# A change to a kernel

A Trainium2 kernel in raw Bass. Each change is traced through the code before it is run; then its result is given, and at the end why.

## The inputs

From the reference program:

~~~python
D_MODEL = 1024
BATCH = 1
SEQ = 512
DEPTH = 1
N_MIXERS = 3
NORM_EPS = 1e-6
RW_HEAD = 64
RW_HEADS = D_MODEL // RW_HEAD
RW_WIDTH = RW_HEADS * RW_HEAD
RW_DECAY_RANK = 64
RW_AAA_RANK = 64
RW_VRES_RANK = 32
RW_GN_EPS = 64e-5
SSD_EXPAND = 2
SSD_WIDTH = SSD_EXPAND * D_MODEL
SSD_HEAD = 64
SSD_HEADS = SSD_WIDTH // SSD_HEAD
SSD_GROUPS = 8
SSD_STATE = 128
SSD_CONV = 4
SSD_CHUNK = 128
SSD_CONV_DIM = SSD_WIDTH + 2 * SSD_GROUPS * SSD_STATE
SB_HEAD = 64
SB_HEADS = D_MODEL // SB_HEAD
SB_WIDTH = SB_HEADS * SB_HEAD
SB_BLOCK = 128
SB_SCALE = 1.0 / math.sqrt(SB_HEAD)
CTX_LEN = 256
GRID_W = 64
F_WIDTH = D_MODEL // 2
F_GROUPS = 4
F_GROUP_DIM = F_WIDTH // F_GROUPS
HEAD_DIM = 64
NA_WIDTH = D_MODEL - F_WIDTH
NA_HEADS = NA_WIDTH // HEAD_DIM
MIX_WIDTH = F_WIDTH + NA_WIDTH
IN_COLS = 2 * F_WIDTH + 4 * NA_WIDTH
WIN_ROWS_MAX = 8
WIN_COLS = 16
EPS = 1e-6
NEG_INF = -1e30
_drawn_inputs = setup_inputs
def setup_inputs(seed=0):
    out = dict(first_inputs(seed))
    for name, value in second_inputs(seed + 1).items():
        if name != "x":
            out[name + "_2"] = value
    return out
def setup_inputs(seed=0):
    import zlib
    import numpy as np
    out = dict(_drawn_inputs(seed))
    spreads = {}
    factors = {'l0_w_up': 5.234,
     'l0_k_k': 3.035,
     'l0_gn_b': 8.0,
     'norm_g_2': 7.303,
     'b_ada_2': 3.648,
     'q_norm_g_2': 8.0,
     'k_norm_g_2': 8.0,
     'rel_bias_2': 46.808}
    for name, (base, spread) in spreads.items():
        noise = np.random.default_rng([zlib.crc32(name.encode()), seed]).standard_normal(out[name].shape)
        drawn = base * np.exp(spread * noise) if base else spread * noise
        out[name] = __import__('jax').numpy.asarray(drawn.astype(out[name].dtype))
    for name, factor in factors.items():
        out[name] = (out[name] * factor).astype(out[name].dtype)
    return out
~~~

## The kernel

This version passes the check below. Parts that the changes do not touch are left out, as marked.

~~~python
import math
from contextlib import ExitStack
import numpy as np
import concourse.bass as bass
from concourse import mybir
T, D, P = 512, 1024, 128
KT, NT = D // P, T // P
PAIRS, HEADS, HD = 8, 16, 64
BLK = 16
LEVELS = 2
CH, NE = 64, T // 64
BATCHES, UNITS = 4, 16
ORDER = [(e, hb) for hb in range(2) for e in range(3)] + [(e, hb) for e in range(3, NE) for hb in range(2)]
GROUPS = len(ORDER)
PLACE = {eh: g for g, eh in enumerate(ORDER)}
DONE_BY = [max(PLACE[e, hb] for e in (2 * j, 2 * j + 1) for hb in range(2)) + 1 for j in range(NT)]
CTX, NAH, GW, GH = 256, 8, 64, 8
# ... lines 18 to 21 left out
RB = 15 * 31
RBW = 7 * 31 + 32
RBPAD = 8
CONST = {}
_at = 0
for _n, _w in [("ident", P), ("eps", 3), ("heads", P), ("gram", 2 * CH), ("level", LEVELS * CH // 2), ("ones", P), ("blocks", CH),
# ... lines 28 to 38 left out
def shape_constants():
    f = np.float32
    i, j = np.arange(P)[:, None], np.arange(P)[None, :]
    s, t = i % CH, j[:, 0:CH]
    strict, incl = (s < t).astype(f), (s <= t).astype(f)
    c = np.zeros((P, CONST_W), f)
    def put(name, a):
        at, w = CONST[name]
        c[:, at:at + w] = a
    put("ident", np.eye(P, dtype=f))
    put("heads", (i // HD == j // HD).astype(f))
    put("gram", np.concatenate([strict, incl], 1))
    levels = []
    for l in range(LEVELS):
        b = BLK << l
        even = np.concatenate([np.arange(a, a + b) for a in range(0, CH, 2 * b)])
        levels.append((s // b == even[None, :] // b + 1).astype(f))
    put("level", np.concatenate(levels, 1))
    put("ones", 1.0)
    put("pick", (i % 32 == j[:, 0:2]).astype(f))
    put("blocks", (s // BLK == t // BLK).astype(f))
    put("reset", np.broadcast_to(np.arange(T) % CH > 0, (P, T)).astype(f))
    cl, key = np.arange(P)[:, None] // GH, np.arange(WIN)[None, :] // GH
    near = []
    for tile in (0, 1, 3):
        q, k = 16 * tile + cl, 16 * tile - 8 + key
        first = np.clip(q - 8, 0, GW - 16)
        near.append(np.where((k >= first) & (k < first + 16), 0.0, -1e30).astype(f))
    w = 2 * np.pi * ((i * j) % P) / P
    put("dft128", np.concatenate([np.cos(w), np.sin(w)], 1) / 256.0)
    put("eps", np.array([[NORM_EPS, GN_EPS, HD * NORM_EPS]], f))
    at = np.concatenate([np.arange(GH, GH + 252), np.arange(1, 4), [0]])
    w = 2 * np.pi * (((at % GH * GW + at // GH)[:, None] * np.arange(T // 2 + 1)[None, :]) % T) / T
    dft = np.zeros((T // 2 + P, T))
    dft[0:T // 2] = np.concatenate([np.cos(w), -np.sin(w[:, 1:T // 2])], 1)
    dft[T // 2, 0:T // 2 + 1] = 1.0 - 2.0 * (np.arange(T // 2 + 1) % 2)
    return c, dft.astype(f), np.concatenate(near, 1)
def rwkv_then_grid_block(nc, x, vecs, consts, dft_t, near, w_in, w_up, a_up, w_out,
# ... lines 77 to 81 left out
    with stack:
# ... lines 83 to 86 left out
        arena = stack.enter_context(nc.sbuf_tensor("arena", [P, END], f32))
# ... lines 88 to 141 left out
        AR = roomA.take(8192).rearrange("p (s c t) -> p s c t", s=2, c=KT)
# ... lines 143 to 146 left out
        V_ = roomA.take(4096)
        V = V_.rearrange("p (t n) -> p t n", t=NT)
        VC = V_.rearrange("p (e n) -> p e n", e=NE)
# ... lines 150 to 166 left out
        side = [slice(HD * i, HD * i + HD) for i in range(2)]
# ... lines 168 to 170 left out
        ROOT = [roomA.take(512), root_b[:, 0:512]]
        E1 = root_b.rearrange("p (e t) -> p e t", e=NE)
        RKT = [ROOT[0], SQ2[1]]
# ... lines 174 to 179 left out
        XST = arena[:, xi0:xi0 + 2048].rearrange("p (b s c e n) -> p b s c e n", b=2, s=2, c=4, e=NE)
        LTB = [a.rearrange("p (q a b) -> p q a b", q=2, a=BLK) for a in (ltb[:, 0:512], ltb[:, 512:1024])]
        gt_at = xi0 + 4096
        XO = [arena[:, at:at + 1024].rearrange("p (q s a b) -> p q s a b", q=2, s=2, a=BLK) for at in (gt_at + 3072, xi0 + 2560)]
# ... lines 184 to 187 left out
        XS = arena[:, ht_at:ht_at + 2048].rearrange("p (g s c n) -> p g s c n", g=4, s=2, c=4)
        XSG = [ROOT[0].rearrange("p (s c n) -> p s c n", s=2, c=4)] + [XS[:, g % 4] for g in range(1, GROUPS)]
        GMG = [arena[:, at:at + 1024].rearrange("p (h c n) -> p h c n", h=2, c=4) for at in (lts_at, lts_at + 1024)] +\
            [GM[g % 4] for g in range(2, GROUPS)]
# ... lines 192 to 194 left out
        RH = roomB2.take(256).rearrange("p (c n) -> p c n", c=4)
        SAV = roomB2.take(1024).rearrange("p (g c h n) -> p g c h n", g=2, c=4, h=2)
        ST = roomB2.take(512).rearrange("p (c n) -> p c n", c=PAIRS)
        STMP = roomB2.take(256).rearrange("p (c n) -> p c n", c=4)
        YL_ = roomB2.take(LEVELS * 256)
        YL = YL_.rearrange("p (l c n) -> p l c n", l=LEVELS, c=4)
        yt3 = roomB2.take(3072)
        YT = [yt3[:, 1024 * i:1024 * i + 1024] for i in range(3)] + [arena[:, xi0 + 2048:xi0 + 3072]]
        YG = [y.rearrange("p (c t) -> p c t", c=KT) for y in YT]
        Z_BANKS, SA_BANK, RHS_BANK, Y_BANK, MODS_BANK = (banks[0], banks[2]), banks[1], banks[6], banks[7], 3
        z_out = [b[:, 0:P].rearrange("p (c n) -> p c n", c=4) for b in Z_BANKS]
        corners = [[b[:, P * w + P:P * w + 2 * P].rearrange("p (c n) -> p c n", c=4) for w in range(2)] for b in Z_BANKS]
        rhs_out, y_out = [b[:, 0:256].rearrange("p (c n) -> p c n", c=4) for b in (RHS_BANK, Y_BANK)]
        sa_out, s_out = [SA_BANK[:, a:a + 256].rearrange("p (c n) -> p c n", c=4) for a in (0, 256)]
        dlo = Room(base, base + 16384)
        XNP = dlo.take(KT * PADT).rearrange("p (c t) -> p c t", c=KT)
        MIX = XNP[:, :, 0:T]
        xn_at = dlo.at
        xn_flat = dlo.take(4096)
        XN = xn_flat.rearrange("p (t n) -> p t n", t=NT)
        UC = xn_flat[:, 0:1024].rearrange("p (s t n) -> p s t n", s=2, t=2)
        UCN = xn_flat[:, 1024:1032].rearrange("p (t g) -> p t g", t=2)
# ... lines 217 to 278 left out
        x_squared, x_scaled, mixed = sem("x_squared"), sem("x_scaled"), sem("mixed")
# ... lines 280 to 298 left out
        z_ready, y_ready, x_grown, x_added = [[sem(f"{n}{l}") for l in range(LEVELS)] for n in
                                              ("z_ready", "y_ready", "x_grown", "x_added")]
        rhs_ready, values_made, rhs_copied, sa_ready, sa_copied, v_beside, y_made, s_made, s_updated, y_copied = [
            sem(n) for n in ("rhs_ready", "values_made", "rhs_copied", "sa_ready", "sa_copied", "v_beside", "y_made", "s_made",
                             "s_updated", "y_copied")]
# ... lines 304 to 312 left out
        stream = [cols(w_in, 4 * D, P)]
        for first in (D, 0):
            stream += [cols(w_in, first + P * b, P) for b in range(KT)]
        stream += [cols(w_in, 2 * D + 256 * b, 256) for b in range(4)]
        split_g = len(stream)
        stream += [cols(w_in, 3 * D + P * b, P) for b in range(KT)]
# ... lines 319 to 354 left out
        def halves(ap, b, s):
            v = ap.rearrange("p (m s b) -> p m s b", s=2, b=b)
            return v[:, :, s, :]
# ... lines 358 to 371 left out
        MODS_BY = {g: {} for g in range(-1, GROUPS + 5)}
# ... lines 373 to 377 left out
        def _(pe):
# ... lines 379 to 425 left out
            for k in range(KT):
                pe.wait_ge(dx_ready, k + 1)
                for wk, x in ((w, HT[:, k, 1:T + 1]), (WMU, DX[:, k, :])):
                    for m in range(2):
                        last = mm(o[side[m], :], wk[:, k, 64 * m:64 * m + 64], x, start=(k == 0 and wk is w),
                                  stop=(k == KT - 1 and wk is WMU), skip_group_check=True)
# ... lines 432 to 439 left out
            for m, name in ((2, "k"), (3, "r")):
                for c in range(KT):
                    lo, hi = split_weights()
                    o = next_bank((name, c))
                    for k in range(KT):
                        if c == 0:
                            pe.wait_ge(mixed, KT * (m - 2) + k + 1)
                        last = split_product(o, lo, hi, XLO[m][k][:, :], XHI[m][k][:, :], k)
                    full(last, (name, c))
                    if m == 3:
                        pe.wait_ge(k_squared, c + 1)
                        o = next_bank(("kss", c))
                        for t in range(NT):
                            last = mm(o[:, 2 * t:2 * t + 2], SQ2[c % 2][:, t * P:(t + 1) * P], heads1[:, 0:P:HD], start=True,
                                      stop=True, skip_group_check=True)
                        last.then_inc(bank_full[where["kss", c][0]], 1)
                        if c:
                            turn_norm(c - 1)
            stored(pe, "low")
            pe.wait_ge(ups_here, 32)
            pe.wait_ge(vectors_ready, 1)
            bonus_bank = out_bank("bonus", 7)
            def bonus(c):
# ... lines 463 to 469 stand in the diff
                else:
                    full(last, "bonus")
            def first_l(c):
                pe.wait_ge(ab_ready, c + 1)
                o = [next_bank(("lt", c, h)) for h in range(2)]
                for j in range(NT):
                    at = slice(j * P, (j + 1) * P)
                    for h in range(2):
                        last = mm(o[h][:, at], AB[side[h], c, at], AR[side[h], 0, c, at], start=True, stop=True,
                                  skip_group_check=True)
                        if j == NT - 1:
                            last.then_inc(bank_full[where["lt", c, h][0]], 1)
            for c in range(KT):
                o = [next_bank((name, c)) for name in ("w", "a")]
                for s, name in ((0, "w"), (1, "a")):
                    mm(o[s][:, :], UPS[side[s], c * P:(c + 1) * P], LOW[side[s], :], start=True, stop=True)\
# ... lines 486 to 488 left out
                pe.wait_ge(mixed, KT * 3)
# ... lines 490 to 503 left out
            first_l(KT - 1)
            def gram(g):
                e, hb = ORDER[g]
                at = slice(e * CH, (e + 1) * CH)
                o = [out_bank(("gram", g, h), 4 + h) for h in range(2)]
                for i in range(4):
                    c = 4 * hb + i
# ... lines 511 to 517 stand in the diff
            def turned(g):
                e, hb = ORDER[g]
                at = slice(e * CH, (e + 1) * CH)
                o = [out_bank(("turn", g, h), 4 + h) for h in range(2)]
                for i in range(4):
# ... lines 523 to 529 stand in the diff
            def off_product(g, l):
                if l == 0:
                    pe.wait_ge(expanded, g + 1)
                    for h in range(2):
                        stored(pe, ("gram", g, h))
                else:
                    pe.wait_ge(x_added[l - 1], g + 1)
                if g:
# ... lines 538 to 557 stand in the diff
                last.then_inc(x_grown[l], 1)
            def rhs_values(g, i):
                e, hb = ORDER[g]
# ... lines 561 to 585 stand in the diff
                pe.wait_ge(rhs_copied, g + 1)
                pe.wait_ge(x_added[LEVELS - 1], g + 1)
                if g:
                    pe.wait_ge(s_updated, min(g, GROUPS - 2))
                    pe.wait_ge(y_copied, g)
                else:
                    stored(pe, ("g", 7))
# ... lines 593 to 605 stand in the diff
                pe.wait_ge(sa_copied, 2 * (g + 1))
                pe.wait_ge(v_beside, 2 * (g + 1))
                if e == 0:
# ... lines 609 to 615 stand in the diff
                    for h in range(2):
                        stored(pe, ("turn", g, h))
                    for i in range(4):
                        for h in range(2):
                            last = mm(s_out[side[h], i, :], BK[:, g % 3, h, i, :], SAV[:, g % 2, i, h, :], start=True,
                                      stop=True, skip_group_check=True)
                    last.then_inc(s_made, 1)
            def modulation(n):
# ... lines 624 to 626 left out
                for r in range(2):
                    for q in range(4):
                        k = 2 * q + r
                        last = mm(banks[MODS_BANK][32 * q:32 * q + 32, 0:256], SILC[:, k, :], w[:, k, :], start=(r == 0),
                                  stop=(r == 1), skip_group_check=True)
                last.then_inc(mods_block, 1)
                block_key[taken[0] - 1] = n + 1
            def turn_mods(n):
                pe.wait_ge(mods_copied, n + 1)
                for h in range(2):
                    at = 256 + 4 * n + 2 * h
                    last = mm(banks[MODS_BANK][:, at:at + 2], MROW[:, h * P:(h + 1) * P], con("pick"), start=True, stop=True,
                              skip_group_check=True)
                if n == 11:
                    last.then_inc(bank_full[MODS_BANK], 1)
            def turn_y(j, piece):
# ... lines 643 to 646 left out
                name, src = ("yT", YT[j]) if piece % 2 == 0 else ("bT", V[:, j, :])
                o = out_bank((name, j, h), 3 if j < 2 else ((3, 0, 1, 2), (1, 2, 7, 4))[j - 2][piece])
                ov = o.rearrange("p (a k e t) -> p a k e t", a=2, k=2, e=2)
                for a in range(2):
                    for e in range(2):
                        first = (h * 512 + e * 256 if src is YT[j] else e * 512 + h * 256) + a * P
                        last = nc.tensor.transpose(ov[:, a, :, e, :], src[:, first:first + P], ident)
# ... lines 654 to 662 left out
            for c in range(KT):
                lo, hi = split_weights()
                o = next_bank(("g", c)) if c < 6 else out_bank(("g", c), (6, 1)[c - 6])
                for k in range(KT):
                    if c == 0:
                        pe.wait_ge(mixed, KT * 3 + k + 1)
# ... lines 669 to 693 left out
            for g in range(-1, GROUPS + 2):
                now, nxt, old = 0 <= g < GROUPS, g + 1 < GROUPS, 0 < g <= GROUPS
                if nxt:
                    off_product(g + 1, 0)
                elif old:
                    for i in range(4):
                        rhs_values(g - 1, i)
                if now:
                    off_product(g, 1)
                if g == GROUPS + 1:
# ... lines 704 to 711 stand in the diff
                    turned(g + 1)
                mods_here(g, 0)
                if nxt:
                    grow(g + 1, 0)
                if now:
                    grow(g, 1)
                if 0 <= g < GROUPS - 2:
                    gram(g + 2)
                if old:
# ... lines 721 to 796 left out
            def project_v(nb):
                w = weights()
                for b3 in range(3):
                    o = next_bank(("vv", nb, b3))
                    for i, t in enumerate(V_TILES[2 * b3:2 * b3 + 2]):
# ... lines 802 to 806 left out
                        for k in range(KT):
                            for h, at in ((0, 4 * P), (1, HD)):
                                last = mm(oi[side[h], :], XNP[:, k, at:at + HD], w[:, k, :], start=(k == 0),
                                          stop=(k == KT - 1), skip_group_check=True)
# ... lines 811 to 832 left out
            def scores(p):
# ... lines 834 to 839 left out
                for i in range(2):
                    mm(o[i][:, 0:WIN], q[i], KTP[rows[i], c, qt * P:qt * P + WIN], start=True, stop=True,
                       skip_group_check=True)
                for i in range(2):
                    mm(o[i][:, WIN:WIN + CTX], q[i], CK[rows[i], c, :], start=True, stop=True, skip_group_check=True)\
# ... lines 845 to 851 left out
            def take_values(p):
# ... lines 853 to 861 left out
                for i in range(4):
                    t = qt + i if i < 2 else 3 + i
                    for h in range(2):
                        last = mm(o[HD * h:HD * h + HD, c * P:(c + 1) * P], VP[:, t, (2 * c + h) * HD:(2 * c + h + 1) * HD],
                                  PT[(2 * p + h) % 4][:, i * P:(i + 1) * P], start=(i == 0), stop=(i == 3),
                                  skip_group_check=True)
# ... lines 868 to 888 left out
            for t in range(2):
                for i, (u, wave, n) in enumerate(((UE, cosines, HD + 1), (UO, sines, HD))):
                    o = next_bank(("uc", i, t))
                    for g in range(4):
                        last = mm(o[:, g * n:(g + 1) * n], u[:, g, t * P:(t + 1) * P], wave, start=True, stop=True,
                                  skip_group_check=True)
                    last.then_inc(bank_full[where["uc", i, t][0]], 1)
            o = next_bank("uc256")
            for g in range(4):
                last = mm(o[0:1, g * (HD + 1):(g + 1) * (HD + 1)], U256[:, g:g + 1], cosines, start=True, stop=True,
                          skip_group_check=True)
# ... lines 900 to 902 left out
            def waves(p):
                o = next_bank(("yf", p))
                at = slice(p * P, (p + 1) * P)
                for t in range(2):
                    stored(pe, ("uc", 0, t))
                    mm(o[:, 0:half], UC[:, 0, t, at], dft[:, t, 0:half], start=(t == 0), stop=False, skip_group_check=True)
                stored(pe, "uc256")
                mm(o[:, 0:half], UCS[:, at], dft[0:1, 2, 0:half], start=False, stop=True, skip_group_check=True)
                for t in range(2):
                    stored(pe, ("uc", 1, t))
                    last = mm(o[:, half:T], UC[:, 1, t, at], dft[:, t, half:T], start=(t == 0), stop=(t == 1),
                              skip_group_check=True)
                full(last, ("yf", p))
            def middle_wave():
                o = next_bank(("yf", 2))[HD:HD + 4, 0:half]
                for t in range(2):
                    mm(o, UCN[:, t, :], dft[:, t, 0:half], start=(t == 0), stop=False, skip_group_check=True)
                full(mm(o, UCS[:, 2 * P:2 * P + 4], dft[0:1, 2, 0:half], start=False, stop=True, skip_group_check=True),
# ... lines 921 to 927 left out
            for n in range(4):
                o = next_bank(("fo", n))
                at = slice(n * P, (n + 1) * P)
                for p in range(2):
                    stored(pe, ("yf", p))
                    mm(o[:, 0:half], w4[:, p, at], YW[:, p, 0:half], start=(p == 0), stop=(p == 1), skip_group_check=True)
                    last = mm(o[:, half:T], W4O[:, p, at], YW[:, p, half:T], start=False, stop=(p == 1),
                              skip_group_check=True)
                    if p == 0:
                        stored(pe, ("yf", 2))
                        mm(o[:, 0:half], W4N[:, at], YN, start=False, stop=False, skip_group_check=True)
# ... lines 939 to 944 left out
            def mixed_rows(oi, nb, slot, at, ks, first):
                for k in ks:
                    wk = slice(k * 256, (k + 1) * 256)
                    mm(oi, MXHI[k][:, at], W2HI[nb][:, wk], start=(first and k == 4), stop=False, skip_group_check=True)
                    mm(oi, MXHI[k][:, at], W2LO[slot][:, wk], start=False, stop=False, skip_group_check=True)
                    last = mm(oi, MXLO[k][:, at], W2HI[nb][:, wk], start=False, stop=(k == 3), skip_group_check=True)
# ... lines 951 to 974 left out
                    full(last, ("z", nb, th))
        @block.sync
        def _(sp):
            def fetch_inverse(b):
                sp.wait_ge(inv_out[b], 16)
                for q in range(2):
                    for s in range(2):
# ... lines 982 to 988 stand in the diff
                sp.dma_start(V[:, t, :], x_t[:, t, :]).then_inc(x_here[t], 16)
            for n, (src, k, w) in enumerate(stream):
                if n == split_g + KT:
                    fetch_inverse(0)
                if n == split_g + KT + 2:
                    fetch_inverse(1)
                if n >= 3:
# ... lines 996 to 1000 left out
                sp.dma_start(block_view(n), src).then_inc(weights_here[n % 3], 16)
                if n == 2:
                    sp.dma_start(UPS[side[0], :], w_up).then_inc(ups_here, 16)
                    sp.dma_start(UPS[side[1], :], a_up).then_inc(ups_here, 16)
                if n == 43:
                    sp.wait_ge(y_made, GROUPS)
# ... lines 1007 to 1009 left out
                if n == 46:
                    sp.dma_start(NEAR, near).then_inc(rel_here, 16)
                    for cl in range(16):
                        src = bass.AP(rel_bias.tensor, RBPAD + 7 - cl, [[31, GH], [RB + 2 * RBPAD, NAH], [1, RBW]])
                        sp.dma_start(REL[cl * GH:(cl + 1) * GH, :], src).then_inc(rel_here, 16)
# ... lines 1015 to 1022 left out
        def _(act):
# ... lines 1024 to 1039 left out
            A(rstd, ssq, ACT.Sqrt, bias=eps, scale=1.0 / D).then_inc(x_squared, 1)
            act.wait_ge(x_rooted, 1)
            for t in (2, 3):
                act.wait_ge(x_here[t], 16)
                A(V[:, t, :], V[:, t, :], ACT.Copy, scale=rstd[:, t:t + 1]).then_inc(x_scaled, 1)
            act.wait_ge(vectors_ready, 1)
            def copy_h(c):
                o = arrived(act, ("hT", c))
                free(A(HT[:, c, 1:T + 1], o[:, :], ACT.Copy, scale=vec("norm", c)), ("hT", c))
            def round_weights(i):
                n = (SPLIT_A + SPLIT_D)[i]
                act.wait_ge(weights_here[n % 3], 16 * (n // 3 + 1))
                A(WHI[n % 3][:, :], WR[n % 3][:, 0:1024], ACT.Copy).then_inc(weights_rounded, 1)
            def round_mix(m, c):
                act.wait_ge(mix_rough, KT * nth_split[m] + c + 1)
                A(XHI[m][c][:, :], MIXES[m][:, c, :], ACT.Copy).then_inc(mix_rounded, 1)
# ... lines 1056 to 1065 left out
            own.did(A(LOW[side[0], :], o[side[0], :], ACT.Tanh))
            free(A(LOW[side[1], :], o[side[1], :], ACT.Copy), "low")
            for c in range(KT):
                round_weights(c + 2)
                free(A(KB[:, c, :], arrived(act, ("k", c))[:, :], ACT.Copy), ("k", c))
                round_mix(3, c)
            def square_k(c):
# ... lines 1073 to 1075 left out
                A(SQ2[c % 2], AR[:, 0, c, :], ACT.Square).then_inc(k_squared, 1)
            def spread_norm(c):
# ... lines 1078 to 1080 left out
                A(KNORM[c].rearrange("p (t n) -> p t n", n=HD), KINV[c % 2].unsqueeze(2).broadcast_to([P, 2 * NT, HD]), ACT.Copy)\
                    .then_inc(k_spread, 1)
            square_k(0)
            for c in range(KT):
# ... lines 1085 to 1090 left out
                free(A(AR[:, 1, c, :], arrived(act, ("r", c))[:, :], ACT.Copy), ("r", c))
                free(A(KINV[c % 2], arrived(act, ("kss", c))[:, 0:2 * NT], ACT.Sqrt), ("kss", c))
            spread_norm(KT - 1)
            def copy_l(c):
                for h in range(2):
# ... lines 1096 to 1099 left out
                    free(A(LTS[h], o[:, :], ACT.Copy), ("lt", c, h))
                    stored(act, ("lt", c, h))
                    dst = bass.AP(lt_dram.tensor, at * NT * P * (P + 1), [[P, P], [P * (P + 1), NT], [1, P]])
                    act.dma_start(dst, LTS[h].rearrange("p (j t) -> p j t", j=NT)).then_inc(lt_out[h], 16)
            def fetch_blocks(q):
                for h in range(2):
                    act.wait_ge(lt_out[h], 32 * (q + 1))
                src = bass.AP(lt_dram.tensor, q * UNITS * P * (P + 1), [[BLK * (P + 1), P], [P, BLK], [1, BLK]])
                act.dma_start(LTB[q // 2][:, q % 2], src).then_inc(lt_back[q // 2], 16)
            def store_inverse(b):
                act.wait_ge(inverted, b + 1)
                dst = bass.AP(inv_dram.tensor, b * 4 * P * BLK * BLK, [[BLK * BLK, P], [P * BLK * BLK, 4], [1, BLK * BLK]])
                act.dma_start(dst, XO[b].rearrange("p q s a b -> p (q s) (a b)")).then_inc(inv_out[b], 16)
            for c in range(KT):
# ... lines 1114 to 1119 left out
                    act.wait_ge(kappa_ready, c)
                stored(act, ("a", c))
                A(KMOD, AB[:, c, :], ACT.Identity, bias=NKA[:, c:c + 1], scale=HKA[:, c:c + 1]).then_inc(kmod_ready, 1)
                act.wait_ge(csum_ready, c + 1)
                csum = CSUM.rearrange("p (e t) -> p e t", e=NE)
                A(E1[:, :, 1:CH + 1], csum, ACT.Exp, scale=-KAPPA)
                A(E2, CSUM, ACT.Exp, scale=KAPPA)
                A(E1[:, :, 0], MID[:, 0:NE], ACT.Exp, scale=KAPPA)
# ... lines 1128 to 1134 stand in the diff
                free(ins, ("v", b, h))
                round_mix(5, c)
                if c in (4, 5):
                    fetch_blocks(c - 4)
                if c >= 1:
                    copy_l(c - 1)
                if c >= 6:
# ... lines 1142 to 1158 left out
            def copy_turned(g):
                for h in range(2):
                    o = arrived(act, ("turn", g, h))
                    free(A(BK[:, g % 3, h], o[:, 0:256].rearrange("p (c n) -> p c n", c=4), ACT.Copy), ("turn", g, h))
            def copy_rhs(g):
                act.wait_ge(rhs_ready, g + 1)
                A(RH, rhs_out, ACT.Copy).then_inc(rhs_copied, 1)
# ... lines 1166 to 1172 stand in the diff
                at = hb * 512 + e % 2 * 256
                A(YT[e // 2][:, at:at + 256].rearrange("p (c n) -> p c n", c=4), y_out, ACT.Copy).then_inc(y_copied, 1)
            def copy_mods(g, k):
                n = MODS_BY[g].get(k, 12)
                if n < 12:
                    act.wait_ge(mods_block, n + 1)
                    A(MROW, banks[MODS_BANK][:, 0:256], ACT.Copy).then_inc(mods_copied, 1)
# ... lines 1180 to 1187 left out
                  scale=1.0 / HD).then_inc(gn_root, 1)
            def take_y(j, h):
                o = arrived(act, ("yT", j, h))
                for i in range(4):
                    c = 4 * h + i
                    ins = A(YG[j][:, c, :], o[:, i * P:(i + 1) * P], ACT.Identity, bias=vec("gn_b", c),
                            scale=vec("gn_w", c))
                free(ins, ("yT", j, h))
            for g in range(-1, GROUPS + 2):
                nxt, old = g + 1 < GROUPS, 0 < g <= GROUPS
                if 0 <= g - 2 < GROUPS:
                    copy_y(g - 2)
                if old:
                    copy_rhs(g - 1)
                if nxt:
                    copy_turned(g + 1)
                copy_mods(g, 0)
                if old:
                    copy_sa(g - 1)
                copy_mods(g, 1)
                copy_mods(g, 2)
                if 9 <= g < 17 and g % 2 == 1:
                    take_y((g - 1) // 4 - 2, (g - 1) % 4 // 2)
                j = (g - 1) // 4 - 1
                if 6 <= g < GROUPS and g % 4 == 2:
                    square_y(j)
                if 7 <= g < GROUPS and g % 4 == 3:
# ... lines 1215 to 1222 left out
            A(SUMS[:, 2:4], SUMS[:, 0:2], ACT.Sqrt, bias=eps, scale=1.0 / D).then_inc(cn_root, 1)
            def square_x1(t):
# ... lines 1225 to 1227 left out
                A(rstd[:, t:t + 1], ssq[:, t:t + 1], ACT.Sqrt, bias=eps, scale=1.0 / D).then_inc(n2_root, 1)
            def take_x1(t):
                for h in range(2):
                    o = arrived(act, ("xT", t, h))
                    for i in range(4):
                        c = 4 * h + i
                        dst = XNP[:, c, HD:HD + T].rearrange("p (col r) -> p r col", r=GH)[:, 2 * t:2 * t + 2, :]
                        ins = A(dst, o[:, i * P:(i + 1) * P].rearrange("p (r col) -> p r col", r=2), ACT.Identity,
# ... lines 1236 to 1261 left out
            def take_v(nb):
                at = slice(nb * 256, (nb + 1) * 256)
                for b3 in range(3):
                    o = arrived(act, ("vv", nb, b3)).rearrange("p (i n) -> p i n", i=2)
                    if b3 < 2:
                        t = V_TILES[2 * b3]
                        ins = A(VP[:, t:V_TILES[2 * b3 + 1] + 1:b3 + 1, at], o, ACT.Copy)
                    else:
                        A(VP[:, 6, at], o[:, 0, :], ACT.Copy)
                        for h, t in ((0, 4), (1, 0)):
                            ins = A(VP[side[h], t, at], o[side[h], 1, :], ACT.Copy)
                    free(ins, ("vv", nb, b3))
            def round_xn():
                stored(act, ("xT", 3, 1))
                for c in range(KT):
                    A(XNHI[c][:, :], XNP[:, c, HD:HD + T], ACT.Copy).then_inc(xn_rounded, 1)
# ... lines 1278 to 1296 left out
            def take_beside(i):
                name, c = BESIDE[i]
                o = arrived(act, (name, c))
                if name == "f":
                    if c:
                        act.wait_ge(folded, c)
                    free(A(FIN, o[:, :], ACT.Copy), (name, c))
# ... lines 1304 to 1318 left out
            def round_mx(c):
                A(MXHI[c][:, :], MIX[:, c, :], ACT.Copy).then_inc(mx_rounded, 1)
            def round_w2(i):
                n = len(stream) - 4 + i
                act.wait_ge(weights_here[n % 3], 16 * (n // 3 + 1))
                A(W2HI[i][:, :], WR[n % 3], ACT.Copy).then_inc(w2_rounded, 1)
            for t in range(2):
                o = arrived(act, ("uc", 0, t))[:, 0:4 * (HD + 1)].rearrange("p (g k) -> p g k", k=HD + 1)
                A(UC[:, 0, t, :].rearrange("p (g k) -> p g k", k=HD), o[:, :, 0:HD], ACT.Copy)
                free(A(UCN[:, t, :], o[:, :, HD], ACT.Copy), ("uc", 0, t))
                free(A(UC[:, 1, t, :], arrived(act, ("uc", 1, t))[:, 0:4 * HD], ACT.Copy), ("uc", 1, t))
            o = arrived(act, "uc256")[0:1, 0:4 * (HD + 1)].rearrange("p (g k) -> p g k", k=HD + 1)
            A(UCS[:, 0:4 * HD].rearrange("p (g k) -> p g k", k=HD), o[:, :, 0:HD], ACT.Copy)
            free(A(UCS[:, 4 * HD:4 * HD + 4], o[:, :, HD], ACT.Copy), "uc256")
            n = len(stream) - 6
            act.wait_ge(weights_here[n % 3], 16 * (n // 3 + 1))
            A(W4N, WR[n % 3][HD:HD + 4, 2 * T:3 * T], ACT.Copy).then_inc(w4n_ready, 1)
            round_w2(0)
            free(A(YW[:, 0, :], arrived(act, ("yf", 0))[:, :], ACT.Copy), ("yf", 0))
            free(A(YN, arrived(act, ("yf", 2))[HD:HD + 4, 0:T // 2 + 1], ACT.Copy), ("yf", 2))
            free(A(YW[:, 1, :], arrived(act, ("yf", 1))[:, :], ACT.Copy), ("yf", 1))
# ... lines 1340 to 1342 left out
            def copy_sines(c):
                A(SINES[:, c, 1:T // 2], arrived(act, ("fo", c))[:, T // 2 + 1:T], ACT.Copy).then_inc(sines_out, 1)
# ... lines 1345 to 1356 left out
        def _(dve):
# ... lines 1358 to 1377 left out
            def mix(m, c):
                ins = STT(MIXES[m][:, c, :], DX[:, c, :], vec("mu_" + "wakrvg"[m], c), HT[:, c, 1:T + 1], MUL, ADD)
                ins.then_inc(mix_rough if m in XHI else mixed, 1)
            def split_mix(m, c):
                dve.wait_ge(mix_rounded, KT * nth_split[m] + c + 1)
                TT(XLO[m][c][:, :], MIXES[m][:, c, :], XHI[m][c][:, :].bitcast(f32), SUB).then_inc(mixed, 1)
# ... lines 1384 to 1400 left out
            for c in range(KT):
                split_mix(3, c)
                stored(dve, ("k", c))
                TS(AR[:, 0, c, :], KB[:, c, :], vec("k_k", c), None, MUL).then_inc(k_scaled, 1)
# ... lines 1405 to 1407 left out
            def norm_k(c):
                free(TT(AR[:, 0, c, :], AR[:, 0, c, :], arrived(dve, ("kn", c))[:, :], MUL), ("kn", c))
# ... lines 1410 to 1420 left out
            def solve(b, part):
                xo = XO[b][:, :, 0]
                if part == 0:
                    own.own(nc.vector.memset(xo, 0.0))
                    own.did(nc.vector.memset(xo.rearrange("p q a b -> p q (a b)")[:, :, 0:BLK * BLK:BLK + 1], 1.0))
# ... lines 1426 to 1434 left out
            for c in range(KT):
# ... lines 1436 to 1443 left out
                own.own(nc.vector.tensor_copy(MID[:, 0:NE], csum[:, :, CH // 2 - 1]))
                TT(csum, csum, MID[:, 0:NE].unsqueeze(2).broadcast_to([P, NE, CH]), SUB).then_inc(csum_ready, 1)
                dve.wait_ge(kmod_ready, c + 1)
                stored(dve, ("kn", KT - 1 if c == KT - 1 else KT - 2))
                own.did(STT(AB[:, c, :], AB[:, c, :], 1.0, AR[:, 0, c, :], ADD, MUL))
# ... lines 1449 to 1452 left out
                TT(RKT[c % 2], KB[:, c, :], AR[:, 1, c, :], MUL).then_inc(rk_ready, 1)
                dve.wait_ge(decays_ready, c + 1)
                own.did(STT(AB[:, c, :], AB[:, c, :], 0.5, E2, MUL, MUL))
                a8 = AR[:, 0, c, :].rearrange("p (e t) -> p e t", e=NE)
                STT(a8, a8, -1.0, E1[:, :, 0:CH], MUL, MUL).then_inc(ab_ready, 1)
                own.did(TT(F[:, c, 0:NE - 1], E1[:, 0:NE - 1, CH], MID[:, NE + 1:2 * NE], MUL))
                r8 = AR[:, 1, c, :].rearrange("p (e t) -> p e t", e=NE)
                own.did(TT(r8, r8, E1[:, :, 1:CH + 1], MUL))
# ... lines 1461 to 1465 left out
            def mask_gram(g, h):
                o = arrived(dve, ("gram", g, h)).rearrange("p (c n) -> p c n", c=4)
                free(TT(GMG[g][:, h], o, gram_mask.unsqueeze(1).broadcast_to([P, 4, 2 * CH]), MUL), ("gram", g, h))
# ... lines 1469 to 1484 left out
            def mask_z(g, l):
                dve.wait_ge(z_ready[l], g + 1)
                b = BLK << l
                m = con("level")[:, l * CH // 2:(l + 1) * CH // 2].rearrange("p (m b) -> p m b", b=b)
                z = z_out[l].rearrange("p c (m b) -> p c m b", b=b)
                TT(halves2(YL[:, l], b, 0), z, m.unsqueeze(1).broadcast_to([P, 4, CH // 2 // b, b]), MUL)\
                    .then_inc(y_ready[l], 1)
            def add_x(g, l):
                dve.wait_ge(x_grown[l], g + 1)
                b = BLK << l
                for w in range(0 if l < LEVELS - 1 else 1, 2):
                    x = halves2(XSG[g][:, w], b, w)
                    ins = TT(x, x, corners[l][w].rearrange("p c (m b) -> p c m b", b=b), ADD)
                ins.then_inc(x_added[l], 1)
            def update(g):
                e, hb = ORDER[g]
# ... lines 1501 to 1503 left out
                st = ST[:, 4 * hb:4 * hb + 4, :]
                f = F[:, 4 * hb:4 * hb + 4, e].unsqueeze(2).broadcast_to([P, 4, HD])
                if e == 0:
                    TT(st, s_out, f, MUL).then_inc(s_updated, 1)
                else:
                    own.own(TT(STMP, s_out, st, ADD))
                    TT(st, STMP, f, MUL).then_inc(s_updated, 1)
# ... lines 1511 to 1542 left out
            for g in range(-1, GROUPS + 1):
                now, nxt, old = 0 <= g < GROUPS, g + 1 < GROUPS, 0 < g <= GROUPS
                if nxt:
                    mask_z(g + 1, 0)
                if now:
                    mask_z(g, 1)
                if 0 <= g - 2 < GROUPS:
# ... lines 1550 to 1552 left out
                if now:
                    add_x(g, 1)
                if 0 <= g < GROUPS - 2:
# ... lines 1556 to 1560 left out
                if 8 <= g <= GROUPS and g % 4 == 0:
# ... lines 1562 to 1564 left out
                if 6 <= g < GROUPS and g % 4 == 2:
                    centre(j)
                if 7 <= g < GROUPS and g % 4 == 3:
# ... lines 1568 to 1688 left out
            def gate_out(qt):
# ... lines 1690 to 1692 left out
                dst = MIX[:, 4:8, :].rearrange("p c (r col) -> p c col r", r=GH)[:, :, 16 * qt:16 * qt + 16, :]
                for i in range(4):
                    ins = STT(dst[:, i], o[:, i], 0.5, g[:, i], MUL, MUL)
# ... lines 1696 to 1754 left out
        def _(pool):
# ... lines 1756 to 1775 left out
            blocks = con("blocks").rearrange("p (m n) -> p m n", n=BLK).unsqueeze(1)
            def expand(g):
                e, hb = ORDER[g]
                if e == 0:
                    pool.wait_ge(inv_back[hb], 128)
                if g >= 4:
                    pool.wait_ge(sa_ready, g - 3)
                x = XST[:, hb, :, :, e, :].rearrange("p s c n -> p (s c) n")
                TT(XSG[g].rearrange("p s c (m n) -> p (s c) m n", n=BLK),
                   x.unsqueeze(2).broadcast_to([P, 8, CH // BLK, BLK]),
                   blocks.broadcast_to([P, 8, CH // BLK, BLK]), MUL).then_inc(expanded, 1)
            def values_beside(g):
                e, hb = ORDER[g]
                if g >= 2:
# ... lines 1790 to 1796 stand in the diff
                                          .rearrange("p (c n) -> p c n", c=4)).then_inc(v_beside, 1)
                pool.wait_ge(v_beside, 2 * g + 2)
            def bonus_v(j):
                pool.wait_ge(y_made, DONE_BY[j])
                v = V[:, j, :].rearrange("p (h n) -> p h n", n=HD)
                TT(v, v, BON[:, 16 * j:16 * j + 16].unsqueeze(2).broadcast_to([P, HEADS, HD]), MUL).then_inc(bv_ready, 1)
                pool.wait_ge(bv_ready, j + 1)
# ... lines 1804 to 1809 left out
            for g in range(GROUPS):
                if g + 2 < GROUPS:
# ... lines 1812 to 1857 left out
_OUT = (1, T, D)
def kernel(**inputs):
    import concourse.bacc as bacc
    from concourse.bass_utils import run_bass_kernel_spmd as run
    g = {k: np.ascontiguousarray(v) for k, v in inputs.items()}
    f = np.float32
    def rows(a):
# ... lines 1865 to 1871 stand in the diff
    parts = [rows(g["l0_norm"])] + [rows(mu[i]) for i in range(6)]
    parts += [rows(g["l0_" + n]) for n in ("w0", "a0", "k_k", "k_a", "r_k")]
    parts += [rows(g["l0_" + n][mixed]) for n in ("gn_w", "gn_b")]
    parts += [rows(g["c_2"]), rows(g["c_ctx_2"]), rows(g["norm_g_2"]), rows(g["b_ada_2"][0])]
    parts += [np.tile(g["q_norm_g_2"][0], 2)[:, None], np.tile(g["k_norm_g_2"][0], 2)[:, None]]
    consts, dft_t, near = shape_constants()
    four = g["w_four_2"][0].reshape(4, P, -1)
    mirrored = np.concatenate([np.zeros_like(four[:, 0:1]), four[:, :HD:-1]], 1)
    four_rows = np.concatenate([four[:, 0:HD].reshape(2 * P, -1), mirrored.reshape(2 * P, -1)], 0)
    dft_t[T // 2 + HD:T // 2 + HD + 4] = four[:, HD]
    arrays = {
        "x": g["x"][0], "vecs": np.concatenate(parts, 1), "consts": consts, "dft_t": dft_t,
# ... lines 1884 to 1887 left out
        "rel_bias": np.pad(g["rel_bias_2"][0][:, ::-1].reshape(NAH, RB), ((0, 0), (RBPAD, RBPAD))),
        "w_out2": g["w_out_2"][0],
    }
    arrays = {k: np.ascontiguousarray(v) for k, v in arrays.items()}
# ... lines 1892 to 1894 left out
    out = nc.dram_tensor("out", (T, D), mybir.dt.float32, kind="ExternalOutput").ap()
    lt_dram = nc.dram_tensor("lt_dram", (HEADS * NT * (P + 1), P), mybir.dt.float32, kind="Internal").ap()
    inv_dram = nc.dram_tensor("inv_dram", (BATCHES * 2 * P, BLK * BLK), mybir.dt.float32, kind="Internal").ap()
    rwkv_then_grid_block(nc, *args, out, lt_dram, inv_dram)
    r = run(nc, [arrays], core_ids=[0])
    return r.results[0]["out"].reshape(_OUT)
~~~

## The check

Each version is built for the chip and then run in the instruction-level simulator with its race detector on. The run must end, and the outputs must be finite and agree with the reference within bounds. A version can fail by a data race, a semaphore race, a deadlock, NaN or inf, wrong values, a read of memory that it has not written, or a refusal by the build. The simulator fills memory that was never written with NaN and refuses most reads of bytes that still belong to an earlier tile.

## Change 1, to the kernel above

~~~diff
--- before.py
+++ after.py
@@ -463,7 +463,7 @@
                 pe.wait_ge(rk_ready, c + 1)
                 for e in range(NE):
                     for h in range(2):
-                        last = mm(bonus_bank[side[1 - h], e * KT + c:e * KT + c + 1], RKT[c % 2][side[h], e * CH:(e + 1) * CH],
+                        last = mm(bonus_bank[side[h], e * KT + c:e * KT + c + 1], RKT[c % 2][side[h], e * CH:(e + 1) * CH],
                                   vec("r_k", c)[side[h], :], start=True, stop=True, skip_group_check=True)
                 if c < KT - 1:
                     last.then_inc(bonus_done, 1)
@@ -511,7 +511,7 @@
                     for s in range(2):
                         for h in range(2):
                             src = (AB, KB)[s]
-                            last = mm(o[h][side[h ^ s], i * P:(i + 1) * P], src[side[h], c, at], AR[side[h], :, c, at],
+                            last = mm(o[h][side[h ^ s ^ 1], i * P:(i + 1) * P], src[side[h], c, at], AR[side[h], :, c, at],
                                       start=True, stop=True, skip_group_check=True)
                             if i == 3 and s == 1:
                                 last.then_inc(bank_full[4 + h], 1)
@@ -523,7 +523,7 @@
                     for s in range(2):
                         for h in range(2):
                             src = (AB, KB)[s]
-                            last = mm(o[h][side[h ^ s], i * CH:(i + 1) * CH], src[side[h], 4 * hb + i, at],
+                            last = mm(o[h][side[h ^ s ^ 1], i * CH:(i + 1) * CH], src[side[h], 4 * hb + i, at],
                                       ident[side[h], side[h]], start=True, stop=True, skip_group_check=True)
                             if i == 3 and s == 1:
                                 last.then_inc(bank_full[4 + h], 1)
@@ -538,20 +538,22 @@
                     pe.wait_ge(x_added[l], g)
                 for i in range(4):
                     for h in range(2):
-                        last = mm(z_out[l][side[h], i, :], GMG[g][side[h], h, i, 0:CH],
-                                  halves(XSG[g][side[h], 0, i, :], BLK << l, 0), start=True, stop=True,
+                        last = mm(z_out[l][side[h], i, :], GMG[g][side[1 - h], h, i, 0:CH],
+                                  halves(XSG[g][side[1 - h], 0, i, :], BLK << l, 0), start=True, stop=True,
                                   skip_group_check=True)
                         if i == 3 and h == 1:
                             last.then_inc(z_ready[l], 1)
                     if l == 0 and g >= 2:
                         rhs_values(g - 2, i)
+                    if l == 1 and g >= 1:
+                        from_state(g - 1, i)
             def grow(g, l):
                 pe.wait_ge(y_ready[l], g + 1)
                 for i in range(4):
                     for h in range(2):
                         xt, y = XSG[g][side[h], 1, i, :], YL[side[h], l, i, :]
                         if l < LEVELS - 1:
-                            mm(corners[l][0][side[h], i, :], xt, halves(y, BLK << l, 0), start=True, stop=True,
+                            mm(corners[l][0][side[1 - h], i, :], xt, halves(y, BLK << l, 0), start=True, stop=True,
                                skip_group_check=True)
                         last = mm(corners[l][1][side[h], i, :], y, halves(xt, BLK << l, 1), start=True, stop=True,
                                   skip_group_check=True)
@@ -561,25 +563,25 @@
                 if i == 0:
                     pe.wait_ge(rhs_copied, g) if g else stored(pe, ("g", 6))
                 for h in range(2):
-                    k = side[1 - h]
-                    last = mm(rhs_out[side[h], i, :], GMG[g][k, h, i, 0:CH],
-                              VC[k, e, (4 * hb + i) * HD:(4 * hb + i + 1) * HD], start=(i == 0), stop=(e == 0),
+                    last = mm(rhs_out[side[h], i, :], GMG[g][side[h], h, i, 0:CH],
+                              VC[side[h], e, (4 * hb + i) * HD:(4 * hb + i + 1) * HD], start=(i == 0), stop=(e == 0),
                               skip_group_check=True)
                 if i == 3:
                     last.then_inc(values_made if e else rhs_ready, 1)
-            def from_state(g):
+            def from_state(g, i):
                 e, hb = ORDER[g]
                 if e == 0:
                     return
                 at = slice(e * CH, (e + 1) * CH)
-                pe.wait_ge(s_updated, PLACE[e - 1, hb] + 1)
-                pe.wait_ge(values_made, sum(ORDER[i][0] > 0 for i in range(g + 1)))
-                for i in range(4):
-                    c = 4 * hb + i
-                    for h in range(2):
-                        last = mm(rhs_out[side[h], i, :], AR[side[h], 0, c, at], ST[side[h], c, :], start=False,
-                                  stop=True, skip_group_check=True)
-                last.then_inc(rhs_ready, 1)
+                if i == 0:
+                    pe.wait_ge(s_updated, PLACE[e - 1, hb] + 1)
+                    pe.wait_ge(values_made, sum(ORDER[j][0] > 0 for j in range(g + 1)))
+                c = 4 * hb + i
+                for h in range(2):
+                    last = mm(rhs_out[side[h], i, :], AR[side[h], 0, c, at], ST[side[h], c, :], start=False,
+                              stop=True, skip_group_check=True)
+                if i == 3:
+                    last.then_inc(rhs_ready, 1)
             def scan_sa(g):
                 e, hb = ORDER[g]
                 at = slice(e * CH, (e + 1) * CH)
@@ -593,13 +595,13 @@
                 for i in range(4):
                     c = 4 * hb + i
                     for h in range(2):
-                        last = mm(sa_out[side[h], i, :], XSG[g][side[h], 1, i, :], RH[side[h], i, :], start=True,
+                        last = mm(sa_out[side[1 - h], i, :], XSG[g][side[h], 1, i, :], RH[side[h], i, :], start=True,
                                   stop=True, skip_group_check=True)
                         if i == 3 and h == 1:
                             last.then_inc(sa_ready, 1)
                     if e:
                         for h in range(2):
-                            mm(y_out[side[1 - h], i, :], AR[side[h], 1, c, at], ST[side[h], c, :], start=(i == 0),
+                            mm(y_out[side[h], i, :], AR[side[h], 1, c, at], ST[side[h], c, :], start=(i == 0),
                                stop=False, skip_group_check=True)
             def scan_out(g):
                 e, hb = ORDER[g]
@@ -609,7 +611,7 @@
                     pe.wait_ge(y_copied, g)
                 for i in range(4):
                     for h in range(2):
-                        last = mm(y_out[side[1 - h], i, :], GMG[g][:, h, i, CH:P], SAV[:, g % 2, i, h, :],
+                        last = mm(y_out[side[h], i, :], GMG[g][:, h, i, CH:P], SAV[:, g % 2, i, h, :],
                                   start=(e == 0 and i == 0), stop=True, skip_group_check=True)
                 last.then_inc(y_made, 1)
                 if e < NE - 1:
@@ -704,8 +706,9 @@
                     project_y(0, 1, 0)
                 if 0 <= g - 2 < GROUPS:
                     scan_out(g - 2)
-                if old:
-                    from_state(g - 1)
+                if old and not now:
+                    for i in range(4):
+                        from_state(g - 1, i)
                 if g in (GROUPS - 1, GROUPS):
                     project_y(0, 0, g - GROUPS + 1)
                 if nxt:
@@ -982,7 +985,7 @@
                         for h in range(2):
                             first = (4 * b + 2 * q + s) * P * BLK * BLK + h * 2 * T * BLK
                             src = bass.AP(inv_dram.tensor, first, [[BLK, CH], [CH * BLK, 2 * NE], [1, BLK]])
-                            dst = XST[side[h], b, s, q * 2:q * 2 + 2].rearrange("p c e n -> p (c e) n")
+                            dst = XST[side[1 - h ^ s], b, s, q * 2:q * 2 + 2].rearrange("p c e n -> p (c e) n")
                             sp.dma_start(dst, src).then_inc(inv_back[b], 16)
             x_t = x.rearrange("(t p) n -> p t n", p=P)
             for t in range(NT):
@@ -1128,7 +1131,7 @@
                 A(MID[:, NE:2 * NE], MID[:, 0:NE], ACT.Exp, scale=-KAPPA).then_inc(decays_ready, 1)
                 b, h = divmod(c, 2)
                 o = arrived(act, ("v", b, h))
-                vh = VC[side[1 - b // 2], 4 * h:4 * h + 4, b % 2 * 256:b % 2 * 256 + 256]
+                vh = VC[side[b // 2], 4 * h:4 * h + 4, b % 2 * 256:b % 2 * 256 + 256]
                 for s in range(2):
                     ins = A(vh.rearrange("p (i s) n -> p i s n", s=2)[:, :, s, :],
                             o[side[s], :].rearrange("p (i n) -> p i n", i=2), ACT.Copy)
@@ -1166,7 +1169,7 @@
             def copy_sa(g):
                 act.wait_ge(sa_ready, g + 1)
                 for h in range(2):
-                    A(SAV[side[h], g % 2, :, h, :], sa_out[side[h]], ACT.Copy).then_inc(sa_copied, 1)
+                    A(SAV[side[1 - h], g % 2, :, h, :], sa_out[side[1 - h]], ACT.Copy).then_inc(sa_copied, 1)
             def copy_y(g):
                 e, hb = ORDER[g]
                 act.wait_ge(y_made, g + 1)
@@ -1790,7 +1793,7 @@
                     pool.wait_ge(s_made, g - 1)
                 pool.wait_ge(expanded, min(g + 3, GROUPS))
                 for h in range(2):
-                    k = side[1 - h]
+                    k = side[h]
                     if h:
                         pool.wait_ge(v_beside, 2 * g + 1)
                     nc.gpsimd.tensor_copy(SAV[k, g % 2, :, h, :], VC[k, e, hb * 256:hb * 256 + 256]
@@ -1865,7 +1868,7 @@
         return a.reshape(-1, P).T
     mu = g["l0_mu"]
     values = np.arange(D).reshape(PAIRS, 2, HD).transpose(1, 0, 2).reshape(-1)
-    mixed = np.arange(D).reshape(PAIRS // 2, 2, 2, HD)[:, :, ::-1].transpose(0, 2, 1, 3).reshape(-1)
+    mixed = np.arange(D).reshape(PAIRS // 2, 2, 2, HD).transpose(0, 2, 1, 3).reshape(-1)
     w_in1, w_out1 = g["l0_w_in"].copy(), g["l0_w_out"][mixed]
     w_in1[:, 2 * D:3 * D] = g["l0_w_in"][:, 2 * D + values]
     w_in1[:, 3 * D:4 * D] = g["l0_w_in"][:, 3 * D + mixed]
~~~

### Trace

1. The hunks, in order.
   - `bonus`: output half goes from `side[1 - h]` to `side[h]`.
   - `gram`, `turned`: output half flips to `h ^ s ^ 1`, banks 4 and 5.
   - `off_product`: operands from `side[1 - h]`. A new `from_state(g - 1, i)` runs inside the l == 1 product.
   - `grow`: corner 0 output goes to `side[1 - h]`, bank 0.
   - `rhs_values`: operands on `side[h]`, bank 6.
   - `from_state`: takes `i`, waits at i == 0, increments `rhs_ready` at i == 3.
   - `scan_sa`, `scan_out`: output halves of `sa_out` and `y_out` change, banks 1 and 7.
   - Main PE loop: `from_state` after `scan_out` is kept only for `old and not now`.
   - `fetch_inverse`: destination half is `1 - h ^ s`.
   - `vh`, `copy_sa`, `values_beside`: halves flip.
   - `kernel`: the `mixed` permutation loses `[::-1]`.

2. Halves of the gram. For h = 0, s = 0 (AB), 0 ^ 0 ^ 1 = 1, so AB lands in the upper half. For s = 1 (KB) it lands in the lower half. `mask_gram` works on all partitions, and the gram mask is built from `s = i % CH`, equal in both halves. Then z reads `GMG[g][side[1 - h], h]`, the AB part, and `rhs_values` reads `side[h]`, the KB part. Both agree.

3. Halves of the inverse. Subtraction binds before `^`, so `1 - h ^ s` is (1 - h) ^ s. X (s = 0) goes to side 1 - h and its transpose (s = 1) to side h. z reads s = 0 on `side[1 - h]`, `grow` reads s = 1 on `side[h]`. Corner 0 lands on side 1 - h, where `add_x` adds it to `XSG[g][:, 0]`, and corner 1 lands on side h. `expand` uses a `blocks` mask repeated per half. The values are consistent.

4. Values. `VC` for blocks b // 2 == 0 is now in the lower half. `rhs_values` reads `VC[side[h]]` and `values_beside` copies `VC[side[h]]` into `SAV[side[h], ..., h, :]`. `sa_out` for head h sits on side 1 - h, and `copy_sa` fills `SAV[side[1 - h], ..., h]`. `BK` holds AB on side 1 - h and KB on side h, which matches. `scan_out` contracts all 128 partitions against AB with sa and KB with v, giving y for h on `side[h]`, the same half as the ST term. `y_out` and `bonus` now follow natural order, as does `mixed` without its reversal. No mismatch appears.

5. Do PE row tiles meet in one bank and quadrant? In `grow(g, 0)`, corner 1 of h = 0 reads partitions 0-63 and writes side 0 of bank 0. The next matmul, corner 0 of h = 1, reads partitions 64-127 and also writes side 0 of bank 0. No wait stands between them. Formerly row tile h wrote only side h here. The Trainium skill's page "PSUM — Partial Sum Buffer" says that two TensorE writes from different row tiles of one tiling mode into one bank and quadrant collide, and each of these writes is 32 columns wide. This is a real hazard from the first `grow(0, 0)`, though it needs the two matmuls to overlap, and their columns are disjoint.

6. Elsewhere: z sends row 1 - h to side h, one row tile per half. `rhs_values` and `from_state` now both send row h to side h. `sa_out` sends row h to side 1 - h. `scan_out` uses all rows. None adds another pair.

7. Are the accumulation bits in bank 6 kept? `rhs_values(g, 0)` has start=True in each half, and later ones have start=False on disjoint columns. `from_state` adds with start=False after all four, since `values_made` is awaited. `values_made` for group g - 1 comes from `rhs_values(g - 1, ...)`, called in `off_product(g + 1, 0)` or in the `elif old` arm, both before `off_product(g, 1)`. That wait is met.

8. Is the other wait, on `s_updated`, met at the new place? The order of groups is (0,0), (1,0), (2,0), (0,1), (1,1), (2,1), (3,0), ...
   - Trip g = -1: `off_product(0, 0)`.
   - Trip g = 0: `off_product(1, 0)`, then `off_product(0, 1)`, with no `from_state`.
   - Trip g = 1: `off_product(2, 0)` runs `rhs_values(0, i)`. `off_product(1, 1)` calls `from_state(0, i)`, where e == 0 and it returns.
   - Trip g = 2: `off_product(3, 0)` runs `rhs_values(1, i)`. `off_product(2, 1)` at i = 0 calls `from_state(1, 0)`. `ORDER[1]` is (1, 0), so the PE waits `s_updated >= PLACE[0, 0] + 1`, which is 1.

9. Who raises `s_updated` to 1? Only `update(0)`, which reads `s_out` of group 0. That result is written in `scan_out(0)`, just before `last.then_inc(s_made, 1)`. The PE loop calls `scan_out(g - 2)` for group 0 in trip g = 2, below `off_product(g, 1)`. So the PE stands at a wait whose producer is later in its own in-order stream. In the old code `from_state(g - 1)` came right after `scan_out(g - 2)`, so the chain could finish.

10. Could DVE pass `update(0)` without `s_made`? The opening lines of `update` are left out. The DVE loop closes the question in another way: in its trip g = 2, `mask_z(2, 1)` waits `z_ready[1] >= 3`. That third increment comes at i == 3 of `off_product(2, 1)`, behind the blocked wait, and the `0 <= g - 2` block follows `mask_z`. The cycle is closed on both sides and does not depend on timing.

11. Later trips: at g = 7, group 6 is (3, 0), which needs `PLACE[2, 0] + 1` = 3, long met. At g = 8, group 7 is (3, 1), which needs `PLACE[2, 1] + 1` = 6, also met. At g = GROUPS the call comes after `scan_out`. Only early groups with adjacent e, such as 1, 2, 4 and 5, are blocked, and group 1 is reached first.

12. Weighing. The data layout holds together. The `s_updated` cycle is certain on every schedule and stops PE and DVE in trip 2. The row-tile overlap in `grow(g, 0)` comes earlier in the program but is only possible, between disjoint columns. The forecast is a deadlock, with the bank conflict as the lesser alternative.

Verdict before the run: it deadlocks (chance of passing: 3 in 100).

### Result

The version failed with a data race.

~~~text
PsumBankConflict: PSUM bank conflict (core 0): PE WRITE(bank0) and the earlier PE WRITE(bank0) both use PSUM bank 0, partitions 0-31, and nothing orders them: the earlier instruction is PE instruction #1106 and engine PE is only synchronized with PE instructions through #1080. PSUM collision: two Tensor Engine matmuls from different row tiles (stationary operands at SBUF partitions 0 and 64, tiling mode 64x64) write the same PSUM bank quadrant (partitions 0-63 and 0-63) without ordering. The PE array runs different row tiles of one tiling mode concurrently; on trn2 this is NRT error 1004 (PSUM_COLLISION) at 4 or more fp32 columns per matmul and silently wrong sums at 1-2 columns.
Prior Instruction I-1480 :  PE Matmult out=[dt.float32@bank0_set+256:[[512, 64], [1, 32]]] in=[dt.float32@arena_set+50904:[[53208, 64], [32, 2], [1, 16]], dt.float32@arena_set+49088:[[53208, 64], [1, 64]]] start_tensor_calc=True stop_tensor_calc=True tile_size=(64, 64) tile_position=(0, 0) 
Current Instruction I-1481 :  PE Matmult out=[dt.float32@bank0_set+128:[[512, 64], [1, 32]]] in=[dt.float32@arena_set+3454400:[[53208, 64], [32, 2], [1, 16]], dt.float32@arena_set+3456200:[[53208, 64], [1, 64]]] start_tensor_calc=True stop_tensor_calc=True tile_size=(64, 64) tile_position=(64, 0) 
~~~

## Trying a fix

Step 5 found it: I-1480 is `corners[0][1]` of h = 0 from row tile 0 (bank 0, +256), I-1481 is `corners[0][0]` of h = 1 from row tile 64 (+128), both on partitions 0-63. The two corners need a completed wait between them; steps 8-10's `s_updated` cycle needs mending too.

~~~diff
--- before.py
+++ after.py
@@ -546,14 +546,19 @@
                     if l == 0 and g >= 2:
                         rhs_values(g - 2, i)
-                    if l == 1 and g >= 1:
+                    if l == 1 and g >= 7:
                         from_state(g - 1, i)
             def grow(g, l):
                 pe.wait_ge(y_ready[l], g + 1)
+                if l < LEVELS - 1:
+                    for i in range(4):
+                        for h in range(2):
+                            xt, y = XSG[g][side[h], 1, i, :], YL[side[h], l, i, :]
+                            last = mm(corners[l][0][side[1 - h], i, :], xt, halves(y, BLK << l, 0), start=True, stop=True,
+                                      skip_group_check=True)
+                    last.then_inc(x_grown[l], 1)
+                    pe.wait_ge(x_grown[l], 2 * g + 1)
                 for i in range(4):
                     for h in range(2):
                         xt, y = XSG[g][side[h], 1, i, :], YL[side[h], l, i, :]
-                        if l < LEVELS - 1:
-                            mm(corners[l][0][side[1 - h], i, :], xt, halves(y, BLK << l, 0), start=True, stop=True,
-                               skip_group_check=True)
                         last = mm(corners[l][1][side[h], i, :], y, halves(xt, BLK << l, 1), start=True, stop=True,
                                   skip_group_check=True)
@@ -707,5 +712,5 @@
                 if 0 <= g - 2 < GROUPS:
                     scan_out(g - 2)
-                if old and not now:
+                if old and (g < 7 or not now):
                     for i in range(4):
                         from_state(g - 1, i)
@@ -1494,5 +1499,5 @@
                     .then_inc(y_ready[l], 1)
             def add_x(g, l):
-                dve.wait_ge(x_grown[l], g + 1)
+                dve.wait_ge(x_grown[l], 2 * g + 2 if l < LEVELS - 1 else g + 1)
                 b = BLK << l
                 for w in range(0 if l < LEVELS - 1 else 1, 2):
~~~

Each phase of `grow(g, 0)` sends a row tile to one half only, and a wait separates the phases. `x_grown[0]` now rises twice per group, so DVE waits for 2g + 2. From trip 7 `from_state` needs only group g - 3 or older, already issued; earlier trips keep the old place after `scan_out`. The risks are a left-out waiter on `x_grown` and the unprinted place of `update`; both look small. Chance of passing: 86 in 100.

The patched version passed the check.

The run confirms the pair ordered and all groups ending; the patched version was not run on a chip. It cures the fault rather than quieting the check. It gives up the interleaved issue of the two corners, and the new `from_state` place for groups 1, 2, 4 and 5, which return to after `scan_out`. No run tested the `from_state` hunks alone, so they are not proven. The printed lines show no other place to mend.

## Why change 1 failed

The deciding rule is in the message and in the Trainium skill's PSUM page: different row tiles of one tiling mode may not write one bank and quadrant unordered. Disjoint columns do not help. Before change 1, corner 0 went to `side[h]`, so in `grow` each half of the bank was written from one row tile. At 32 columns per matmul both sources give error 1004, so a run on trn2 could end with that error (not run).

The trace in hindsight. Step 5 found the exact pair, but step 12 ranked it as "only possible, between disjoint columns" below the deadlock. Two things were assumed: that disjoint columns soften the conflict, and that the checker needs a real overlap in time. The PSUM page says another address in the same bank and quadrant still collides, and the message asks only whether anything orders the pair. `grow(g + 1, 0)` at g = -1 precedes the trip g = 2 where steps 8 and 9 place the deadlock, so the conflict is met first.

No run reached the deadlock. Its PE side follows from the printed lines: `from_state(1, 0)` waits for `s_updated` at 1, before `scan_out(0)` is issued. The patched version lacks it, since its `g < 7` arm moves that call after `scan_out`. Step 10's claim of a cycle "closed on both sides" goes further than the lines it quotes: the contents of the DVE block are not printed. The PE side alone suffices if `update(0)` waits for `s_made`, which only the blocked `scan_out(0)` raises to 1; that wait would stand in the lines of `update` that are left out, so it is likely but not shown. Step 12's "certain on every schedule" rests on the same left-out lines and claims more than they allow.

To carry over. When a change moves matmul operands or outputs to other partition halves, list row tile, bank and quadrant for each of them and for every matmul that no wait for completion or explicit drain separates from it; two row tiles of one tiling mode in one bank and quadrant with no wait for completion or explicit drain between them are a fault even on disjoint columns, to be ranked by where they first occur in the program.
